# A change to a kernel

A Trainium2 kernel in raw Bass. Each change is traced through the code before it is run; then its result is given, and at the end why.

## The inputs

From the reference program:

~~~python
D_MODEL = 1024
BATCH = 1
SEQ = 256
DEPTH = 2
N_A_LAYERS = (DEPTH + 1) // 2
N_B_LAYERS = DEPTH // 2
DIFF_HEAD_DIM = 64
DIFF_V_DIM = 2 * DIFF_HEAD_DIM
DIFF_HEADS = D_MODEL // DIFF_V_DIM
MOBA_HEAD_DIM = 64
MOBA_HEADS = D_MODEL // MOBA_HEAD_DIM
MOBA_BLOCK = 256
MOBA_TOPK = 3
D_FF = 4 * D_MODEL
REL_BUCKETS = 32
REL_MAX_DIST = 128
REL_HEADS = 2 * DIFF_HEADS
Q_BLOCK = 128
DEEPNORM_ALPHA = (2 * DEPTH) ** 0.25
DEEPNORM_BETA = (8 * DEPTH) ** -0.25
LN_EPS = 1e-5
N_MIXERS = 2
N_HEADS = 16
HEAD_DIM = 64
ATTN_WIDTH = N_HEADS * HEAD_DIM
NSA_KV_GROUPS = 4
NSA_Q_PER_GROUP = N_HEADS // NSA_KV_GROUPS
CMP_BLOCK = 32
CMP_STRIDE = 16
CMP_HIDDEN = 2 * HEAD_DIM
SLC_BLOCK = 64
SLC_TOPK = 16
WINDOW = 512
FORCE_SCORE = 1.0e4
NSA_IN_COLS = ATTN_WIDTH + 6 * NSA_KV_GROUPS * HEAD_DIM + 3 * N_HEADS
FOX_IN_COLS = 3 * ATTN_WIDTH + N_HEADS
FOX_F_BIAS_INIT = 3.0
ROPE_THETA = 10000.0
PEER_HEADS = 8
PEER_N_KEYS = 128
PEER_N_EXPERTS = PEER_N_KEYS * PEER_N_KEYS
def setup_inputs(seed=0):
    out = dict(first_inputs(seed))
    for name, value in second_inputs(seed + 1).items():
        if name != "x":
            out[name + "_2"] = value
    return out
def setup_inputs(seed=0):
    import zlib
    import numpy as np
    out = dict(_drawn_inputs(seed))
    spreads = {}
    factors = {'lam_a': 8.0,
     'subln_a': 8.0,
     'l0_attn_norm_2': 6.565,
     'l0_cmp_pe_k_2': 8.0,
     'l0_cmp_pe_v_2': 8.0,
     'l0_ffn_norm_2': 8.0,
     'l0_peer_wq_2': 3.946,
     'l0_peer_keys_2': 3.954,
     'l0_peer_u_2': 4.386,
     'l0_peer_v_2': 3.958,
     'l1_attn_norm_2': 6.081,
     'l1_f_bias_2': 4.15,
     'l1_ffn_norm_2': 8.0,
     'l1_peer_wq_2': 4.276,
     'l1_peer_keys_2': 4.287,
     'l1_peer_u_2': 4.701,
     'l1_peer_v_2': 4.228,
     'final_norm_2': 2.791}
    for name, (base, spread) in spreads.items():
        noise = np.random.default_rng([zlib.crc32(name.encode()), seed]).standard_normal(out[name].shape)
        drawn = base * np.exp(spread * noise) if base else spread * noise
        out[name] = __import__('jax').numpy.asarray(drawn.astype(out[name].dtype))
    for name, factor in factors.items():
        out[name] = (out[name] * factor).astype(out[name].dtype)
    return out
~~~

## The kernel

This version passes the check below. Parts that the changes do not touch are left out, as marked.

~~~python
from contextlib import ExitStack
import math
import numpy as np
import concourse.bass as bass
from concourse import mybir
F32 = mybir.dt.float32
F32R = mybir.dt.float32r
U32 = mybir.dt.uint32
ALU = mybir.AluOpType
ACT = mybir.ActivationFunctionType
AX = mybir.AxisListType
P = 128
SEQ = 256
TILES = SEQ // P
D = 1024
# ... lines 16 to 19 left out
HD = 64
# ... lines 21 to 35 left out
P_HEADS, N_KEYS, TOPK = 8, 128, 16
SLOTS = P_HEADS * TOPK
RING = 8
# ... lines 39 to 45 left out
FIRST = {name: SEQUENCE.index(name) for name in SEQUENCE}
CMP, NSA_OUT, WQ0, FOX, WQ1 = (N_PANELS + n for n in (0, 4, 6, 10, 18))
SLICE = 4
TICKS = SLOTS // SLICE
WINDOWS = [(layer, t) for layer in range(2) for t in range(TILES)]
# ... lines 51 to 55 left out
SOURCES = ("selected", "window")
# ... lines 57 to 59 left out
          ["H0", "S0a", "S0b", "!E0"],
          ["H1", "S1a", "S1b", "P0a", "!E1", "B0", "B1"],
          ["H2", "G0", "G1", "S2a", "S2b", "P1a", "O0", "!E2", "C0"],
          ["H3", "S3a", "S3b", "P2a", "O1", "!E3"],
          ["G2", "c0", "S4a", "S4b", "P3a", "O2", "!m", "!E4", "!x", "G3"],
          ["S5a", "S5b", "P4a", "O3", "!n", "!E5", "C1"],
          ["S6a", "S6b", "P5a", "O4", "!E6", "X0"],
          ["S7a", "S7b", "P6a", "O5", "!E7", "e0", "e1"],
          ["P7a", "O6"], ["O7"],
          ["o0", "o1"], ["u0", "u1", "!r"], ["e2", "e3", "D1", "E1"]]
def nsa_plan(t):
    plan = []
    for i in range(NSA_BATCHES + 2):
        names = in_batch("S", t, i) if i < NSA_BATCHES else []
        names = names + ([f"O{i - 2}"] if i >= 2 else [])
        names = names + (in_batch("P", t, i - 1) if 1 <= i <= NSA_BATCHES else [])
        plan.append((6 + i, names))
    return plan + [(16, ["o0", "o1"]), (17, ["u0"]), (18, ["u1"])]
def fox_plan(t):
    plan = [(2, ["x0", "x1"]), (3, ["f", "q0"]), (4, ["q1", "Q0"]), (5, ["c", "k0", "Q1"]),
            (6, ["k1", "K0"]), (7, ["v0", "K1"]), (8, ["v1"])]
    for i in range(BATCHES + 2):
        names = in_batch("S", t, i) if i < BATCHES else []
        names = names + ([f"O{i - 2}"] if i >= 2 else [])
        names = names + (in_batch("P", t, i - 1) if 1 <= i <= BATCHES else [])
        plan.append((9 + i, names))
    return plan + [(15, ["o0", "o1"]), (16, ["u0"]), (17, ["u1"])]
def added_late(plan):
    return sorted([(tick + 1 + (name[0] in "fu"), name) for tick, names in plan for name in names], key=lambda m: m[0])
LATE_ROUTE = [(20, ["y0", "y1"]), (21, ["w0"]), (22, ["W0", "w1", "s0"]), (23, ["W1", "w2", "s1"]),
# ... lines 90 to 96 stand in the diff
NUMBER = {key: n for n, key in enumerate(ORDER)}
N_MIDDLE = sum(key[0] == "middle" for key in ORDER)
BANK = [FRONT_BANKS[n % len(FRONT_BANKS)] if n < N_MIDDLE else SHADOW_BANKS[n % len(SHADOW_BANKS)]
        for n in range(len(ORDER))]
def held_before(n, bank):
    return max((m for m in range(n) if BANK[m] == bank), default=None)
def by_dve(key):
    return key[1][0] in ("TGCceSOu" if key[0] == "middle" else "fSOu")
EMPTIED = {key: sum(by_dve(k) == by_dve(key) for k in ORDER[:n + 1]) for n, key in enumerate(ORDER)}
WEIGHTS = {"w": 0, "i": 0, "q": 0, "k": 2, "v": 4, "u": 6}
USES = [key for key in ORDER if key[1][0] in "wqkvuH" or key[1] == "i0"]
LAST_USE = {("route00", "i0"): ("route00", "i1")}
SOFTENED = [(stage, int(name[1])) for stage, name in ORDER if name[0] == "O"]
NORM_NUMBER = {("nsa", 0): 1, ("nsa", 1): 2, ("fox", 0): 3, ("ffn1", 0): 4, ("fox", 1): 5, ("ffn1", 1): 6}
def panel_source(key):
    stage, name = key
    if name[0] == "H":
        return CMP + int(name[1])
    if stage in ("middle", "nsa1"):
        return NSA_OUT + int(name[1])
# ... lines 117 to 127 stand in the diff
def pieces_before(window):
    return sum(len(pieces) for pieces in CHOSEN[:window])
def piece_of(window, slot):
    return pieces_before(window) + sum(first * TOPK <= slot for first, _ in CHOSEN[window])
LAST_ROUND, WIDE = (len(WINDOWS) - 1) * SLOTS, 2 * RING
def v_place(n):
    return n % RING if n < LAST_ROUND else (n - LAST_ROUND) % WIDE
def v_landings(n):
    if n < LAST_ROUND:
        return n // RING + 1
    return (n - LAST_ROUND) // WIDE + 1 + (LAST_ROUND // RING if v_place(n) < RING else 0)
# ... lines 139 to 144 stand in the diff
          "cbias": TILES * CW, "cmask": TILES * CW, "bdmask": 8, "iota": TOPK}
C_AT = {}
_at = 0
for _n, _w in CONSTS.items():
    C_AT[_n] = (_at, _w)
    _at += _w
C_COLS = _at
SMALL = {"wgate": KT * 48, "w2k": GROUPS * 2 * HD, "w2v": GROUPS * HD, "pe": 2 * GROUPS * CMP_KT,
         "wf": KT * HEADS}
S_AT = {}
_at = 0
for _n, _w in SMALL.items():
    S_AT[_n] = (_at, _w)
    _at += _w
S_COLS_SMALL = _at
Z_WORDS = 17408
def shape_constants():
    c = np.zeros((P, C_COLS), np.float32)
    def put(name, a):
        at, w = C_AT[name]
        a = np.asarray(a, np.float32).reshape(a.shape[0], -1)
        c[:a.shape[0], at:at + w] = a
    q = np.arange(P)
    put("ident", np.eye(P))
    first = np.where(q[None, :] <= q[:, None], 0.0, NEG)
    second = np.where(np.arange(SEQ)[None, :] <= q[:, None] + P, 0.0, NEG)
    put("causal", np.concatenate([first, second], 1))
    put("upto", np.stack([(t * P + q)[:, None] <= np.arange(SEQ)[None, :] for t in range(TILES)], 1))
    half = HD // 2
    inv = np.power(np.float32(10000.0), -np.arange(half, dtype=np.float32) / np.float32(half)).astype(np.float32)
# ... lines 175 to 218 left out
def over(base, dims):
    return bass.AP(base.tensor, base.offset, [list(base.ap[0])] + [list(d) for d in dims])
def build(nc, x, panels, gains, consts, line_consts, rel_bias, lam, subln, small, fbias, keys, u0, v0, u1, v1, out,
# ... lines 222 to 224 left out
    with ExitStack() as ctx:
        def sb(name, shape, dt=F32):
            return ctx.enter_context(nc.sbuf_tensor(name, shape, dt))
        def sem(name):
            return ctx.enter_context(nc.semaphore(name))
# ... lines 230 to 244 left out
        gate_w = sb("gate_w", [P, TILES, SLOTS])
        experts = sb("experts", [P, TILES, SLOTS], U32)
        zero = sb("zero", [P, P])
        hdot = sb("hdot", [P, TILES, SLOTS])
        wslot = sb("wslot", [P, RING])
        ksc = sb("ksc", [P, 2 * P_HEADS, N_KEYS])
# ... lines 251 to 327 left out
        top_i = z(2, P_HEADS, TOPK)
        best = z(P_HEADS, TOPK)
        pos = z(SLOTS, dt=U32)
        pos_f = z(2, SLOTS)
        pick = z(2, SLOTS)
# ... lines 333 to 335 left out
        vrow = [z(D) for _ in range(RING)]
        diag = [z(P) for _ in range(RING)]
        z = Cut(0, ring.rearrange("p s d -> p (s d)"))
        vrow += [z(D) for _ in range(WIDE - RING)]
# ... lines 340 to 347 left out
        keysT = z(2 * P_HEADS, N_KEYS)
# ... lines 349 to 351 left out
        wqT = scratch.rearrange("p (a b) -> p a b", a=2 * P_HEADS)
        eq = scratch.rearrange("p (a b) -> p a b", a=SLOTS)
# ... lines 354 to 400 left out
        pt_ready = sem("pt_ready")
        o_done = sem("o_done")
        o_read = sem("o_read")
        up_done = sem("up_done")
        hid_ready = sem("hid_ready")
        hidt_done = sem("hidt_done")
        hidt_ready = sem("hidt_ready")
        down_done = sem("down_done")
        roped = sem("roped")
        twinned = sem("twinned")
        gate_logits = sem("gate_logits")
        xt_all_ready = sem("xt_all_ready")
        gate_exps_ready = sem("gate_exps_ready")
        v_kept = sem("v_kept")
        cmp_logits = sem("cmp_logits")
        cmp_exps = sem("cmp_exps")
        cmp_ready = sem("cmp_ready")
        bank_filled = sem("bank_filled")
        act_emptied = sem("act_emptied")
        dve_emptied = sem("dve_emptied")
        xn_ready = sem("xn_ready")
        folded = sem("folded")
        gate_in = sem("gate_in")
        gate_log = sem("gate_log")
        logf_ready = sem("logf_ready")
        peak_ready = sem("peak_ready")
        soft_ready = sem("soft_ready")
        gates_ready = sem("gates_ready")
        final_ready = sem("final_ready")
        u_landed = [sem(f"u_landed{s}") for s in range(RING)]
# ... lines 431 to 436 stand in the diff
        diag_ready = sem("diag_ready")
        waits_passed = sem("waits_passed")
        PRIMED = [qk_done, s_done, s_read, pt_done, o_done, o_read, pt_ready, qk_ready]
        AHEAD = 2
        class Phases:
            def __init__(self, eng):
                self.eng, self.n = eng, 0
            def __call__(self):
                self.n += 1
                self.eng.drain().then_inc(phase_end, 1)
                self.eng.wait_ge(phase_end, 4 * self.n)
        def apart(eng, *waits):
            for s, value in waits:
                eng.wait_ge(s, value)
            eng.sem_inc(waits_passed, 1)
        class Ticks:
            def __init__(self, steps):
                self.steps, self.at = steps, next(steps, None)
            def upto(self, tick):
                while self.at is not None and self.at <= tick:
                    self.at = next(self.steps, None)
        def merged(stages):
            due = [(next(steps), n, steps) for n, steps in enumerate(stages)]
            while due:
                tick, n, steps = min(due, key=lambda d: d[:2])
                yield tick
                after = next(steps, None)
                due = [d for d in due if d[1] != n] + ([] if after is None else [(after, n, steps)])
        def shadow_bank(key):
            return ps[:, BANK[NUMBER[key]], :]
# ... lines 467 to 486 left out
        def _(sp):
            sp.dma_start(h[:, :, :], x.rearrange("(t p) d -> p t d", p=P)).then_inc(first_loaded, 16)
            sp.wait_ge(first_loaded, 16 * 5)
            def load(n, half, slot):
                at = slice(half * PANEL // 2, (half + 1) * PANEL // 2)
                sp.dma_start(ring[:, slot, at], panels[n, :, at]).then_inc(landed[slot][half], 16)
# ... lines 493 to 519 left out
        def _(pe):
            phase = Phases(pe)
            mm, tr = nc.tensor.matmul, nc.tensor.transpose
            def transposed(turn, t):
                src = {"h": h, "xn": xn, "o": o}[TURNED[turn]]
                for kt in range(KT):
                    if NORMED[turn] and kt % 4 == 0:
                        pe.wait_ge(normed, 2 * TILES * sum(n is not None for n in NORMED[:turn]) + 2 * t + kt // 4 + 1)
# ... lines 528 to 548 left out
            def project(first, split, count, done):
                def one(i2, u, leads=False):
                    slot = (first + u) % 2
                    parts = ring_hi[:, slot, :], ring_lo[:, slot, :]
# ... lines 553 to 578 left out
            def project_out(first, done):
                for t in range(TILES):
                    for u in range(2):
                        slot = (first + u) % 2
                        parts = ring_hi[:, slot, :], ring_lo[:, slot, :]
# ... lines 584 to 600 left out
            def narrow(w, cols):
                pe.wait_ge(xt_all_ready, 1)
                for t in range(TILES):
                    for k in range(KT):
                        last = mm(ps[:, 4 + t, 0:cols], xT_all[:, k, t * P:(t + 1) * P], w[:, k * cols:(k + 1) * cols],
                                  start=k == 0, stop=k == KT - 1)
                last.then_inc(gate_logits, 1)
            def attend(call):
# ... lines 609 to 619 left out
                def scores(i, u):
                    p = i * 2 + (base + u)
                    apart(pe, (qk_ready, p + (AHEAD + 1)), (s_read, p + AHEAD))
                    for m in range(2):
                        own = slice(m * HD, (m + 1) * HD)
                        q, k = qkT[u][own, 0:SEQ], qkT[u][own, SEQ + CW:]
# ... lines 626 to 661 left out
            def mlp(layer):
# ... lines 663 to 665 left out
                def parts_of(rel):
                    slot = (first + rel) % 2
                    return ring_hi[:, slot, :], ring_lo[:, slot, :]
# ... lines 669 to 719 left out
                        turn_hidden(MLP_CH - 1)
                pe.wait_ge(hidt_ready, base + MLP_CH)
                for n in range(2):
                    for k in range(4):
                        if n == 0:
                            split_step(2 * MLP_CH - 1, 0, k)
                        last = block(2 * MLP_CH - 1, hT[1], k, 0, n, stop=k == 3)
                    last.then_inc(down_done, 1)
                for k in range(4):
                    for n in range(2):
                        last = block(2 * MLP_CH - 2, hT[0], k, 1, n)
                    if k % 2 == 1:
                        last.then_inc(panel_used, 1)
                for n in range(2):
                    if n == 1 and SKEWED[turns + 1]:
                        transposed(turns + 1, 0)
                    for k in range(4):
                        last = block(2 * MLP_CH - 1, hT[1], k, 1, n, stop=k == 3)
                    last.then_inc(down_done, 1)
                pe.drain().then_inc(panel_used, 2)
            def bank(key):
                last = held_before(NUMBER[key], BANK[NUMBER[key]])
                if last is not None:
                    emptied(pe, ORDER[last])
                return shadow_bank(key)
            def late_panel(key):
                n = N_PANELS + USES.index(key)
                pe.wait_ge(landed[n % 2][0], 16 * (n // 2 + 1))
                return ring[:, n % 2, :]
# ... lines 749 to 761 stand in the diff
                for k in range(4):
                    last = tr(to[:, k * P:(k + 1) * P], src[:, (4 * b + k) * P:(4 * b + k + 1) * P], ident)
                last.then_inc(bank_filled, 1)
            def turn_projected(key, blocks):
                emptied(pe, (key[0], key[1].lower()))
                to = bank(key)
                for j in range(4):
                    last = tr(to[:, j * P:(j + 1) * P], blocks[:, j, :], ident)
                last.then_inc(bank_filled, 1)
            def project_late(key):
                w, to = late_panel(key), bank(key)
                for k in range(KT):
                    last = mm(to, tokT[:, k, :], w[:, k * NC:(k + 1) * NC], start=k == 0, stop=k == KT - 1)
                last.then_inc(bank_filled, 1)
            def route(stage, layer, t, begin, plan):
                for tick, names in plan:
                    yield begin + tick
                    for name in names:
                        key = stage, name
                        if name[0] == "y":
                            pe.wait_ge(xn_ready, NORM_NUMBER[("nsa", "ffn1")[layer], t])
                            turn_half(key, xn[:, t, :])
                        elif name[0] == "i":
                            emptied(pe, (stage, "y1"))
                            w, b, to = late_panel((stage, "i0")), int(name[1]), bank(key)
                            for k in range(KT):
                                at = k * NC + b * NC // 2
                                last = mm(to[:, 0:NC // 2], tokT[:, k, :], w[:, at:at + NC // 2], start=k == 0, stop=k == KT - 1)
                            last.then_inc(bank_filled, 1)
# ... lines 791 to 828 left out
            def nsa_batch(key):
# ... lines 830 to 832 left out
                if kind == "S":
                    emptied(pe, ("middle", f"E{t}"))
                    m, keys_of, to = "ab".index(key[1][2]), (t + 1) * P, bank(key)
                    own = slice(m * HD, (m + 1) * HD)
                    for j in range(BATCH // 2):
                        last = mm(to[:, j * keys_of:(j + 1) * keys_of], turned_q[t][own, g * BATCH // 2 + j, :],
                                  turned_k[own, source, g, 0:keys_of], start=True, stop=True)
# ... lines 840 to 934 left out
            def fox_scores(key, t):
                b, m, keys = int(key[1][1]), "ab".index(key[1][2]), (t + 1) * P
                own, to = slice(m * HD, (m + 1) * HD), bank(key)
                for j in range(BATCH // 2):
                    pair = b * BATCH // 2 + j
                    at, one = to[:, j * keys:(j + 1) * keys], m * HD + 2 * pair + m
                    mm(at, qT[own, pair, :], kT[own, pair, 0:keys], start=True, stop=False)
                    last = mm(at, over(ident[own, one:one + 1], [[0, P]]), cT[own, 0:keys], start=False, stop=True)
# ... lines 943 to 987 left out
            def beside():
                for stage, begin, plan in STAGES:
                    if stage == "middle":
                        yield from middle(stage, begin, plan)
                    elif stage == "nsa1":
# ... lines 993 to 1024 left out
            for tick in range(len(WINDOWS) * TICKS):
# ... lines 1026 to 1028 left out
        def _(act):
# ... lines 1030 to 1035 left out
            def upper(first, rel, i4=0, steps=range(CHUNKS)):
                slot = (first + rel) % 2
                for c in steps:
                    if c % 2 == 0:
                        act.wait_ge(landed[slot][c // 2], i4 * 8 + 16 * ((first + rel) // 2 + 1))
                    copy(ring_hi[:, slot, c * CH:(c + 1) * CH],
                         ring[:, slot, c * CH:(c + 1) * CH]).then_inc(hi_ready, 1)
# ... lines 1043 to 1148 left out
                def evict_hidden(j, to):
                    act.wait_ge(hidt_done, j + (base + 1))
                    copy(to[:, 0], ps[:, 6:8, :].rearrange("p a (b c) -> p (a b) c", b=2))\
                        .then_inc(hidt_hi, 1)
                relu(0, 0, 0)
                upper(first, 1)
                relu(1, 0, 0)
                square()
                with act.Fori(0, MLP_CH - 2) as j:
                    evict_hidden(j, hT[0])
                    relu(0, j + 1, j * 2 + 1)
                    upper(first, 2, j * 2)
                    relu(1, j + 1, j * 2 + 1)
                    square()
                    upper(first, 3, j * 2)
                j = MLP_CH - 2
                evict_hidden(j, hT[0])
                relu(0, j + 1, j * 2 + 1)
                upper(first, 2 * j + 2)
                relu(1, j + 1, j * 2 + 1)
                square()
                upper(first, 2 * j + 3, steps=[0, 1])
                evict_hidden(j + 1, hT[1])
                upper(first, 2 * j + 3, steps=[2, 3])
            def expert_gates(tick):
                t, slot = tick // TICKS % TILES, tick % TICKS * SLICE
                cols = hdot[:, t, slot:slot + SLICE]
                act.wait_ge(u_used, (tick + 1) * SLICE)
                f(cols, cols, ACT.Gelu_apprx_tanh)
                act.drain()
# ... lines 1179 to 1188 stand in the diff
                        act.wait_ge(v_used, v_before(n) + 1)
                    f(diag[v_place(n)], ident, ACT.Copy, scale=own[:, s:s + 1]).then_inc(diag_ready, 1)
            def load_late_gain(name):
                src = bass.AP(gains.tensor, {"fox": 10, "ffn1": 11, "final": 12}[name] * D, [[0, P], [1, D]])
                act.dma_start(late_gain[name], src).then_inc(late_gain_landed[name], 16)
            def copy_bank(key, to, src):
                filled(act, key)
                copy(to, src).then_inc(act_emptied, 1)
            def fours(key):
                return shadow_bank(key).rearrange("p (a b) -> p a b", a=4)
            def root():
                nonlocal roots
                f(stat[:, 56:57], zero[:, 0:1], ACT.Sqrt)
                roots += 1
                act.wait_ge(squares_ready, roots)
                f(stat[:, 0:1], stat[:, 16:17], ACT.Sqrt).then_inc(root_ready, 1)
            def gate_exps(window, piece):
                lo, hi = CHOSEN[window][piece]
                act.wait_ge(logits_ready, pieces_before(window) + piece + 1)
                f(best[:, lo:hi], best[:, lo:hi], ACT.Exp).then_inc(exps_ready, 1)
            def route(stage, layer, t, begin, plan):
                moments = [(begin + tick + (begin + tick >= 0), names) for tick, names in plan]
                if stage == "route00":
                    names = plan[0][1]
                    at = names.index("s1") + 1
                    moments = [(begin, names[:at] + ["g0"] + names[at:])]
                moments += [(chosen_at(stage, begin, piece), [f"g{piece}"])
                            for piece in range(stage == "route00", len(CHOSEN[TILES * layer + t]))]
                for tick, names in sorted(moments, key=lambda m: m[0]):
                    yield tick
                    for name in names:
                        key, i = (stage, name), int(name[1])
                        if name == "y0":
                            if stage == "route00":
# ... lines 1223 to 1230 left out
                        elif name[0] in "wW":
                            if stage == "route01" and name == "w0":
# ... lines 1233 to 1255 left out
            def middle(stage, begin, plan):
                yield begin
                act.wait_ge(gate_logits, 1)
                f(gates[:, :, :], ps[:, 4:6, 0:3 * HEADS], ACT.Exp, scale=-1.0).then_inc(gate_exps_ready, 1)
# ... lines 1260 to 1302 left out
            def fox(stage, t, begin, plan):
                yield begin + 1
                root()
                for tick, name in added_late([(tick, [n for n in names if n[0] != "u"]) for tick, names in plan]):
                    yield begin + tick
                    for name in (name,):
# ... lines 1309 to 1311 left out
                        elif kind == "f":
                            act.wait_ge(gate_in, t + 1)
                            f(zf[:, 1, t, :], zf[:, 1, t, :], ACT.Exp, scale=-1.0)
# ... lines 1315 to 1333 left out
            def beside():
                return merged([middle(stage, begin, plan) if stage == "middle" else
                               nsa(stage, begin, plan) if stage == "nsa1" else
# ... lines 1337 to 1386 left out
            for tick in range(len(WINDOWS) * TICKS):
# ... lines 1388 to 1391 left out
        def _(dve):
            phase = Phases(dve)
            v = nc.vector
            def inverse_roots(at, n):
# ... lines 1396 to 1405 left out
                v.tensor_scalar(r, r, -0.5, 1.5, ALU.mult, ALU.add)
# ... lines 1407 to 1409 left out
            def residual(source, t, n):
# ... lines 1411 to 1416 left out
                v.scalar_tensor_tensor(out=a, in0=a, scalar=ALPHA, in1=b, op0=ALU.mult, op1=ALU.add)
                dve.drain()
                v.bn_stats(bstat[:, t, n, :], a)
            def variance(t):
# ... lines 1421 to 1423 left out
                v.tensor_scalar(stat[:, 16 + t:17 + t], stat[:, 49 + 2 * t:50 + 2 * t], LN_EPS, None, ALU.add)\
# ... lines 1425 to 1427 left out
            def normalize(t, norm, kinds):
# ... lines 1429 to 1433 left out
                for half in range(2):
                    at = slice(half * NC, (half + 1) * NC)
                    last = v.scalar_tensor_tensor(out=h[:, t, at], in0=h[:, t, at], scalar=stat[:, t:t + 1], in1=b[:, at],
                                                  op0=ALU.mult, op1=ALU.add)
# ... lines 1438 to 1442 left out
                v.tensor_tensor_reduce(out=o[:, t, :], in0=h[:, t, :], in1=h[:, t, :], scale=1.0, scalar=0.0,
                                       op0=ALU.mult, op1=ALU.add, accum_out=stat[:, t:t + 1])
                dve.drain()
                v.tensor_scalar(stat[:, 16 + t:17 + t], stat[:, t:t + 1], 1.0 / D, RMS_EPS, ALU.mult, ALU.add)\
# ... lines 1447 to 1460 left out
            def attend(call):
                base, kind = PAIRS * call, KIND[call]
                def soften(i, u):
                    p = i * 2 + (base + u)
                    apart(dve, (pt_done, p + (AHEAD - 1)), (s_done, p + (AHEAD + 1)))
                    v.scalar_tensor_tensor(out=S[u], in0=ps[:, 2:4, 0:S_COLS], scalar=SCALE,
                                           in1=bias[:, bass.ds(i * 4 + 2 * u, 2), :], op0=ALU.mult, op1=ALU.add)\
# ... lines 1468 to 1472 left out
                def finish(i, u):
# ... lines 1474 to 1482 left out
                    if kind == "diff":
# ... lines 1484 to 1487 left out
                        v.tensor_tensor(o[:, :, bass.ds(at, P)], over(otmp[u], [[P, TILES], [1, P]]),
                                        over(otmp[u][:, 2 * P:4 * P], [[P, TILES], [1, P]]), ALU.add).then_inc(o_read, 1)
                        dve.drain()
                        for t in range(TILES):
                            a = o[:, t, at:at + P]
                            v.tensor_tensor_reduce(out=otmp[u][:, t * P:(t + 1) * P], in0=a, in1=a, scale=1.0, scalar=0.0,
                                                   op0=ALU.mult, op1=ALU.add,
# ... lines 1495 to 1513 left out
            def lower(name, rel, i2=0, steps=range(CHUNKS)):
                slot = (FIRST[name] + rel) % 2
                for c in steps:
                    dve.wait_ge(hi_ready, i2 * CHUNKS + (CHUNKS * (FIRST[name] + rel) + c + 1))
                    at = slice(c * CH, (c + 1) * CH)
                    v.tensor_tensor(ring_lo[:, slot, at], ring[:, slot, at], ring_hi[:, slot, at].bitcast(F32),
# ... lines 1520 to 1580 left out
            def rotate(t, at, heads):
# ... lines 1582 to 1592 left out
                v.tensor_tensor(every(pj[:, t, at:], HD), every(rot[0], HD), every(rot[1], HD), ALU.add).then_inc(roped, 1)
                dve.drain()
            def rank_head(head, scores):
# ... lines 1596 to 1605 left out
                v.tensor_tensor(cd, over(kv, [[1, TOPK], [0, TOPK]]), over(kv[:, 1, :], [[0, TOPK], [1, TOPK]]), ALU.add)
# ... lines 1607 to 1609 left out
                v.tensor_copy(over(top_i[:, 0, bass.ds(head, 1), :], [[SLOTS, 2], [1, TOPK]]), ki)
# ... lines 1611 to 1619 left out
                v.tensor_copy(over(best[:, bass.ds(head, 1), :], [[1, TOPK]]), cv)
                dve.drain()
                v.tensor_copy(pos[:, bass.ds(head * TOPK, TOPK)], ci)
            def choose(t, first_head, last_head):
# ... lines 1624 to 1631 left out
                for c in range(2):
# ... lines 1633 to 1640 left out
                    v.tensor_reduce(pick[:, c, at], eq_at, AX.X, ALU.add)
                    dve.drain()
                v.scalar_tensor_tensor(out=experts[:, t, at], in0=pick[:, 0, at], scalar=float(N_KEYS),
                                       in1=pick[:, 1, at], op0=ALU.mult, op1=ALU.add).then_inc(routed, 1)
            def gate_logits(lo, hi):
                v.tensor_copy(pos_f[:, 0, lo:hi], over(best[:, lo:hi], [[TOPK, hi - lo]]))
                dve.drain()
                v.tensor_tensor(best[:, lo:hi], best[:, lo:hi], over(pos_f[:, 0, lo:hi], [[1, hi - lo], [0, TOPK]]),
                                ALU.subtract).then_inc(logits_ready, 1)
            def gate_norm(window, piece):
                t, (lo, hi) = window % TILES, CHOSEN[window][piece]
                dve.wait_ge(exps_ready, pieces_before(window) + piece + 1)
                v.tensor_reduce(pos_f[:, 0, lo:hi], best[:, lo:hi], AX.X, ALU.add)
                dve.drain()
                v.reciprocal(pos_f[:, 1, lo:hi], pos_f[:, 0, lo:hi])
                dve.drain()
                v.tensor_tensor(over(gate_w[:, t, lo * TOPK:], [[TOPK, hi - lo], [1, TOPK]]), best[:, lo:hi],
                                over(pos_f[:, 1, lo:hi], [[1, hi - lo], [0, TOPK]]), ALU.mult).then_inc(gates_ready, 1)
                dve.drain()
            def expert_dots(tick):
                t = tick // TICKS % TILES
                if tick == 0:
                    for b in (6, 7):
                        emptied(dve, ORDER[held_before(len(ORDER), b)])
                if tick % TICKS == 0:
                    dve.drain()
                    for c in range(2):
                        v.tensor_copy(dotted[:, c, :], xn[:, t, c * NC:(c + 1) * NC])
                    dve.drain()
                for n in range(tick * SLICE, (tick + 1) * SLICE):
                    s, slot = n % RING, n % SLOTS
                    dve.wait_ge(u_landed[s], 16 * (n // RING + 1))
                    row = over(urow[s], [[NC, 2], [1, NC]])
# ... lines 1674 to 1682 stand in the diff
            def norm_late(t, g, to_sem):
                v.tensor_tensor_reduce(out=mix, in0=h[:, t, :], in1=h[:, t, :], scale=1.0, scalar=0.0,
                                       op0=ALU.mult, op1=ALU.add, accum_out=stat[:, 0:1])
                dve.drain()
                v.tensor_scalar(stat[:, 16:17], stat[:, 0:1], 1.0 / D, RMS_EPS, ALU.mult, ALU.add)\
                    .then_inc(squares_ready, 1)
                inverse_roots(0, 1)
                if g == "ffn0":
                    dve.wait_ge(gain_landed[1], 16 * 3)
                else:
                    dve.wait_ge(late_gain_landed[g], 16)
                v.scalar_tensor_tensor(out=xn[:, t, :], in0=h[:, t, :], scalar=stat[:, 0:1], in1=late_gain[g],
                                       op0=ALU.mult, op1=ALU.mult).then_inc(to_sem, 1)
                dve.drain()
            def route(stage, layer, t, begin, plan):
                window = TILES * layer + t
                for head in range(P_HEADS):
                    yield ranked_at(stage, begin, head)
                    emptied(dve, (stage, f"t{head}" if stage == "route00" and head < 2 else f"s{head // 2}"))
                    rank_head(head, ksc[:, 2 * head:2 * head + 2, :])
                    dve.drain()
                    for piece, (lo, hi) in enumerate(CHOSEN[window]):
                        if hi == head + 1:
                            yield chosen_at(stage, begin, piece)
                            choose(t, lo, hi)
                            gate_logits(lo, hi)
                            gate_norm(window, piece)
            def soften(key):
                t, i, depth = block_of(key)
                keys_of = (t + 1) * P
# ... lines 1713 to 1717 left out
                v.scalar_tensor_tensor(out=a, in0=over(shadow_bank(key), [[keys_of, heads], [1, keys_of]]),
                                       scalar=SCALE,
                                       in1=over(const("causal")[:, t * P:], [[0, heads], [1, keys_of]]),
                                       op0=ALU.mult, op1=ALU.add).then_inc(dve_emptied, 1)
# ... lines 1722 to 1725 left out
            def add_batch(key):
# ... lines 1727 to 1740 left out
                for j in range(BATCH):
                    own = slice(j * HD, (j + 1) * HD)
                    last = v.scalar_tensor_tensor(out=acc[:, own], in0=shadow_bank(key)[:, own], scalar=share[:, j:j + 1],
                                                  in1=acc[:, own], op0=ALU.mult, op1=ALU.add)
                last.then_inc(dve_emptied, 1)
            def add_out(key):
# ... lines 1747 to 1749 left out
                v.tensor_tensor(a, shadow_bank(key), a, ALU.add).then_inc(dve_emptied, 1)
# ... lines 1751 to 1755 left out
            def cmp_shares():
# ... lines 1757 to 1761 left out
                v.tensor_reduce(zf[:, 0], cmp_s, AX.X, ALU.add)
# ... lines 1763 to 1771 left out
            def middle(stage, begin, plan):
# ... lines 1773 to 1778 left out
                v.tensor_scalar(gates[:, :, :], gates[:, :, :], 1.0, None, ALU.add)
# ... lines 1780 to 1782 left out
                for tick, names in plan:
                    yield begin + tick
                    for name in names:
                        key, kind, i = (stage, name), name[0], int(name[1]) if name[1].isdigit() else 0
                        if kind == "T":
                            filled(dve, key)
                            for half in range(2):
                                own = slice(half * HD, (half + 1) * HD)
                                last = v.tensor_tensor(over(blk[i][own], [[CW, 2], [2 * CW, CMP_KT], [1, N_CMP]]),
                                                       over(shadow_bank(key)[own, half:], [[SEQ, 2], [2, CMP_KT], [CMP_STRIDE, N_CMP]]),
                                                       over(sw("pe")[own, 2 * i * CMP_KT:], [[CMP_KT, 2], [1, CMP_KT], [0, N_CMP]]),
                                                       ALU.add)
# ... lines 1795 to 1805 left out
                        elif name == "C0":
                            filled(dve, key)
                            for m in range(2):
                                own = slice(m * HD, (m + 1) * HD)
                                last = v.tensor_copy(kcT[own, :, m, :], shadow_bank(key)[own, 0:GROUPS * CW]
# ... lines 1811 to 1821 left out
                        elif kind == "c":
                            filled(dve, key)
                            for t in range(TILES):
                                last = v.scalar_tensor_tensor(
# ... lines 1826 to 1828 left out
                                    op0=ALU.mult, op1=ALU.add)
# ... lines 1830 to 1835 left out
                        elif kind == "e":
                            filled(dve, key)
                            a = gathered_mix[i // 2][:, i % 2 * NC:(i % 2 + 1) * NC]
                            if i // 2 == 0:
                                dve.drain()
                                v.tensor_tensor(a, shadow_bank(key), a, ALU.add).then_inc(dve_emptied, 1)
# ... lines 1842 to 1864 left out
            def fox(stage, t, begin, plan):
# ... lines 1866 to 1868 left out
                for tick, name in added_late(plan):
                    yield begin + tick
                    for name in (name,):
                        key, kind, i = (stage, name), name[0], int(name[1]) if len(name) > 1 else 0
                        if kind == "f":
                            a, b = zf[:, 0, t, :], zf[:, 1, t, :]
                            filled(dve, key)
                            v.tensor_tensor(a, shadow_bank(key)[:, 0:HEADS], fb_row[:, :], ALU.add).then_inc(dve_emptied, 1)
# ... lines 1877 to 1905 left out
            def beside():
                return merged([middle(stage, begin, plan) if stage == "middle" else
                               nsa(stage, begin, plan) if stage == "nsa1" else
# ... lines 1909 to 1912 left out
            for (step, arg), meets in zip(SCHEDULE, MEETS):
# ... lines 1914 to 1922 left out
                elif step == "lines":
                    for k in range(2):
                        a = lam_row[:, 2 * k * HD:(2 * k + 1) * HD]
                        v.tensor_tensor_reduce(out=a, in0=a, in1=lam_row[:, (2 * k + 1) * HD:(2 * k + 2) * HD],
                                               scale=1.0, scalar=0.0, op0=ALU.mult, op1=ALU.add,
                                               accum_out=stat[:, 60 + k:61 + k])
                    dve.wait_ge(line_done, 1)
                    v.tensor_tensor(lines, ps[0:HEADS, 0, 0:LINE], linemask, ALU.add).then_inc(lines_ready, 1)
                elif step == "lambda":
                    v.tensor_tensor(stat[:, 62:63], stat[:, 61:62], stat[:, 60:61], ALU.subtract)
                    dve.drain()
                    v.tensor_scalar(stat[:, 62:63], stat[:, 62:63], -LAM_INIT, None, ALU.add)
                    dve.drain()
                elif step == "attend":
                    attend(arg)
                elif step == "heads":
                    dve.drain()
                    v.tensor_scalar(stat[:, 16:32], stat[:, 0:16], 1.0 / (2 * HD), LN_EPS, ALU.mult, ALU.add)\
                        .then_inc(squares_ready, 1)
                    inverse_roots(0, HEADS)
                    v.tensor_scalar(stat[:, 0:16], stat[:, 0:16], 1.0 - LAM_INIT, None, ALU.mult)
                    dve.drain()
                    scale_heads(0)
                elif step == "turn":
                    lower_turned(turns)
                    if NORMED[turns] not in (None, "heads"):
                        norms += len(NORMED[turns][1])
                    turns += 1
                elif step == "dense":
                    dense(arg, done)
                    done += WIDTH[arg]
                elif step == "norm":
                    for n in range(2):
                        residual(arg[0], 0, n)
                    variance(0)
                    normalize(0, norms, arg[1])
                    residual(arg[0], 1, 0)
                elif step == "mlp":
                    mlp(arg)
                    mlps += 1
                if meets:
                    phase()
            steps = Ticks(beside())
            steps.upto(-1)
# ... lines 1967 to 1972 stand in the diff
        def _(pool):
            phase = Phases(pool)
            g = nc.gpsimd
            def stage_pairs(call):
                base, kind = PAIRS * call, KIND[call]
                with pool.Fori(0, PAIRS // 2) as i:
                    for u in range(2):
                        p = i * 2 + (base + u)
                        apart(pool, (s_done, p + (AHEAD - 1)))
                        g.tensor_copy(stage[u][:, :, 0, :], pj[:, :, bass.ds(i * (2 * P) + u * P, P)])
                        last = g.tensor_copy(stage[u][:, :, 1, :], pj[:, :, bass.ds(i * (2 * P) + (D + u * P), P)])
                        last.then_inc(staged, 1)
            def gather_u(tick):
                layer, t = WINDOWS[tick // TICKS]
                for n in range(tick * SLICE, (tick + 1) * SLICE):
                    s, slot = n % RING, n % SLOTS
                    if n >= RING:
                        pool.wait_ge(u_used, n - RING + 1)
                    g.indirect_dma_start(out=urow[s], out_offset=None, in_=(u0, u1)[layer],
                                         in_offset=bass.IndirectOffsetOnAxis(ap=experts[:, t, slot:slot + 1], axis=0))\
                        .then_inc(u_landed[s], 16)
            def gather_v(tick):
                layer, t = WINDOWS[tick // TICKS]
                for n in range(tick * SLICE, (tick + 1) * SLICE):
                    s, slot = v_place(n), n % SLOTS
                    if v_before(n) is None:
                        filled(pool, ("route11", "w3"))
                    elif n >= RING:
                        pool.wait_ge(v_used, v_before(n) + 1)
                    g.indirect_dma_start(out=vrow[s], out_offset=None, in_=(v0, v1)[layer],
                                         in_offset=bass.IndirectOffsetOnAxis(ap=experts[:, t, slot:slot + 1], axis=0))\
                        .then_inc(v_landed[s], 16)
            for (step, arg), meets in zip(SCHEDULE, MEETS):
                if step == "attend":
                    stage_pairs(arg)
                elif step == "dense" and arg == "in0":
                    for slot in range(2):
                        pool.wait_ge(landed[slot][1], 16)
# ... lines 2011 to 2035 left out
            pool.wait_ge(proj_read, 2 * AHEAD + 2 * sum(WIDTH.values()))
            g.tensor_copy(kept_v, over(pj[:, 1, KV_AT + 3 * GROUPS * HD:], [[2 * GROUPS * HD, 2], [1, GROUPS * HD]]))\
                .then_inc(v_kept, 1)
            for tick in range(-1, len(WINDOWS) * TICKS):
                after = tick + 1
                if after < len(WINDOWS) * TICKS:
                    pool.wait_ge(routed, piece_of(after // TICKS, after % TICKS * SLICE))
# ... lines 2043 to 2045 left out
def kernel(**inputs):
# ... lines 2047 to 2085 left out
    keys = np.stack([a[f"l{n}_peer_keys_2"].reshape(2 * P_HEADS, N_KEYS, P).transpose(2, 0, 1).reshape(P, -1)
# ... lines 2087 to 2102 left out
~~~

## The check

Each version is built for the chip and then run in the instruction-level simulator with its race detector on. The run must end, and the outputs must be finite and agree with the reference within bounds. A version can fail by a data race, a semaphore race, a deadlock, NaN or inf, wrong values, a read of memory that it has not written, or a refusal by the build. The simulator fills memory that was never written with NaN and refuses most reads of bytes that still belong to an earlier tile.

## Change 1, to the kernel above

~~~diff
--- before.py
+++ after.py
@@ -90,7 +90,7 @@
               (24, ["W2", "w3", "s2"]), (25, ["W3"]), (26, ["s3"])]
 STAGES = [("middle", -20, list(enumerate(MIDDLE))),
           ("route00", -1, [(0, ["y0", "y1", "i0", "j0", "t0", "i1", "j1", "t1", "w1", "w2", "W1", "s1", "w3", "W2", "s2", "W3", "s3"])]),
-          ("nsa1", 0, nsa_plan(1)), ("route01", 1, LATE_ROUTE),
+          ("nsa1", 4, nsa_plan(1)), ("route01", 5, LATE_ROUTE),
           ("fox0", TICKS, fox_plan(0)), ("route10", TICKS, LATE_ROUTE),
           ("fox1", 2 * TICKS, fox_plan(1)), ("route11", 2 * TICKS, LATE_ROUTE)]
 ORDER = [(stage, name) for stage, _, plan in STAGES for _, names in plan for name in names if name[0] != "!"]
@@ -117,11 +117,11 @@
     base = {"route0": WQ0, "route1": WQ1}.get(stage[:-1], FOX)
     return base + WEIGHTS[name[0]] + int(name[1])
 LATE_RANKS = [24, 25, 26, 27, 35, 36, 37, 38]
-CHOSEN = [[(0, 1), (1, 3), (3, P_HEADS)]] + [[(0, P_HEADS // 2), (P_HEADS // 2, P_HEADS)]] * 3
-CHOICES = {"route00": [-1, 1, 7], "route01": [28, 40], "route10": [28, 40], "route11": [28, 40]}
+CHOSEN = [[(0, 1), (1, 3), (3, 5), (5, P_HEADS)]] + [[(0, P_HEADS // 2), (P_HEADS // 2, P_HEADS)]] * 3
+CHOICES = {"route00": [-1, 1, 4, 9], "route01": [28, 40], "route10": [28, 40], "route11": [28, 40]}
 def ranked_at(stage, begin, head):
     if stage == "route00":
-        return [-1, -1, 0, 2, 3, 4, 5, 6][head]
+        return [-1, -1, 0, 2, 3, 6, 7, 8][head]
     return begin + LATE_RANKS[head]
 def chosen_at(stage, begin, piece):
     return (0 if stage == "route00" else begin) + CHOICES[stage][piece]
@@ -139,6 +139,10 @@
 def v_before(n):
     m = n - LAST_ROUND
     return n - RING if m < RING else n - WIDE if m >= WIDE else None
+LAST_ROWS = len(WINDOWS) * SLOTS - 2 * SLICE
+SUMMED = list(range(LAST_ROWS + 1, LAST_ROWS + 2 * SLICE, 2))
+def by_pe(n):
+    return n + 1 - sum(m <= n for m in SUMMED)
 CHUNKS = 4
 CH = PANEL // CHUNKS
 CONSTS = {"ident": P, "causal": S_COLS, "upto": TILES * SEQ, "rcos": TILES * HD, "rsin": TILES * HD,
@@ -431,6 +435,7 @@
         v_landed = [sem(f"v_landed{s}") for s in range(WIDE)]
         u_used = sem("u_used")
         v_used = sem("v_used")
+        last_weights_ready = sem("last_weights_ready")
         routed = sem("routed")
         logits_ready = sem("logits_ready")
         exps_ready = sem("exps_ready")
@@ -749,13 +754,15 @@
             def expert_slice(tick):
                 for n in range(tick * SLICE, (tick + 1) * SLICE):
                     slot, s = n % SLOTS, v_place(n)
+                    if n in SUMMED:
+                        continue
                     if slot == 0 and n > 0:
                         pe.wait_ge(folded, n // SLOTS)
                     pe.wait_ge(v_landed[s], 16 * v_landings(n))
-                    pe.wait_ge(diag_ready, n + 1)
+                    pe.wait_ge(diag_ready, by_pe(n))
                     for c in range(2):
                         last = mm(ps[:, c, :], diag[s], vrow[s][:, c * NC:(c + 1) * NC],
-                                  start=slot == 0, stop=slot == SLOTS - 1)
+                                  start=slot == 0, stop=slot == SLOTS - 1 or n == SUMMED[-1] - 1)
                     last.then_inc(v_used, 1)
             def turn_half(key, src):
                 to, b = bank(key), int(key[1][1])
@@ -1179,10 +1186,14 @@
                 act.wait_ge(gates_ready, piece_of(tick // TICKS, slot))
                 own = wslot[:, tick % 2 * SLICE:(tick % 2 + 1) * SLICE]
                 for s in range(SLICE):
-                    f(own[:, s:s + 1], cols[:, s:s + 1], ACT.Copy, scale=gate_w[:, t, slot + s:slot + s + 1])
+                    last = f(own[:, s:s + 1], cols[:, s:s + 1], ACT.Copy, scale=gate_w[:, t, slot + s:slot + s + 1])
+                if tick * SLICE >= LAST_ROWS:
+                    last.then_inc(last_weights_ready, 1)
                 act.drain()
                 for s in range(SLICE):
                     n = tick * SLICE + s
+                    if n in SUMMED:
+                        continue
                     if v_before(n) is None:
                         filled(act, ("route11", "w3"))
                     elif n >= RING:
@@ -1674,9 +1685,16 @@
                     v.tensor_tensor_reduce(out=row, in0=row, in1=dotted, scale=1.0, scalar=0.0,
                                            op0=ALU.mult, op1=ALU.add, accum_out=hdot[:, t, slot:slot + 1])\
                         .then_inc(u_used, 1)
+            def sum_row(n):
+                a, weight = h[:, n // SLOTS % TILES, :], n % (2 * SLICE)
+                dve.wait_ge(last_weights_ready, 1 + (n - LAST_ROWS) // SLICE)
+                dve.wait_ge(v_landed[v_place(n)], 16 * v_landings(n))
+                dve.drain()
+                v.scalar_tensor_tensor(out=a, in0=vrow[v_place(n)], scalar=wslot[:, weight:weight + 1], in1=a,
+                                       op0=ALU.mult, op1=ALU.add)
             def fold(window):
                 t = window % TILES
-                dve.wait_ge(v_used, SLOTS * (window + 1))
+                dve.wait_ge(v_used, by_pe(SLOTS * (window + 1) - 1))
                 a = over(h[:, t, :], [[NC, 2], [1, NC]])
                 v.tensor_tensor(a, ps[:, 0:2, :], a, ALU.add).then_inc(folded, 1)
                 dve.drain()
@@ -1967,6 +1985,9 @@
             for tick in range(len(WINDOWS) * TICKS):
                 expert_dots(tick)
                 steps.upto(tick)
+            for n in SUMMED:
+                sum_row(n)
+            dve.drain()
             fold(3)
             norm_late(1, "final", final_ready)
         @block.gpsimd
~~~

### Trace

1. The hunks in order.
 - STAGES: `("nsa1", 4, …)` replaces begin 0, and `("route01", 5, LATE_ROUTE)` replaces begin 1. Touched: the ticks at which each engine takes those steps.
 - CHOSEN and CHOICES for window 0 go from three pieces to four; `ranked_at` for route00 becomes `[-1, -1, 0, 2, 3, 6, 7, 8]`. Touched: counts of `routed`, `logits_ready`, `exps_ready`, `gates_ready`.
 - New names `LAST_ROWS`, `SUMMED`, `by_pe`.
 - New semaphore `last_weights_ready`.
 - PE `expert_slice` skips summed rows, waits `diag_ready` at `by_pe(n)`, and moves the last `stop`.
 - ACT increments `last_weights_ready` and builds no diag for summed rows.
 - DVE gains `sum_row` (h, vrow, wslot); `fold` waits on a smaller `v_used`.
 - The DVE loop end runs `sum_row` four times, a drain, then `fold(3)`.

2. Numbers first. SLOTS = 8*16 = 128, SLICE = 4, TICKS = 32, and WINDOWS has 4 entries, so window w covers ticks 32w to 32w+31. LAST_ROUND = 384, WIDE = 16, LAST_ROWS = 512 - 8 = 504, SUMMED = 505, 507, 509, 511.

3. Does the order in which PE fills banks still match ORDER? ORDER is built from STAGES by list position and by plan, not by begin, so NUMBER and BANK stand. nsa1 last fills at 4+18 = 22; route01 fills from 5+20 = 25 to 5+26 = 31; fox0 starts at 32+2 = 34. The stages stay disjoint and in the same sequence, so the fill order agrees with NUMBER.

4. Does window 0's new split reach the gathers in time? Pieces are heads 0, 1-2, 3-4, 5-7, chosen at -1, 1, 4, 9. In `DVE route`, head 2 is ranked at 0 and its piece is yielded at 1; head 4 is ranked at 3, piece at 4; head 7 at 8, piece at 9. The first slots needed are 16 (tick 4), 48 (tick 12) and 80 (tick 20). On the gather side, `piece_of(0, 48)` = 3 and `piece_of(0, 80)` = 4. All are in time. ACT's `gate_exps` takes the four pieces by the same `chosen_at`, with piece 0 through the name "g0" as before.

5. Does window 1 still get its first piece in time? `route01` is layer 0, t 1, so window = 1, with pieces (0, 4) and (4, 8). DVE's `ranked_at` gives begin + LATE_RANKS: 29, 30, 31, 32 for heads 0 to 3. After head 3, `hi == head + 1` holds and the generator yields `chosen_at` = 5 + 28 = 33. Only after that yield does `choose(t, lo, hi)` run, which carries `.then_inc(routed, 1)`. Before the change these were 25 to 28 and 29.

6. When does the step labelled 33 run on DVE? The printed loop is `for tick in range(...): expert_dots(tick); steps.upto(tick)`. `Ticks.upto` advances only while `self.at <= tick`, and `merged` yields a tick before running the body that belongs to it. So `choose` for window 1 is in the DVE stream after `expert_dots(33)`; even head 3's ranking, labelled 32, is behind `expert_dots(32)`.

7. What does `expert_dots(32)` need? Its first row is n = 128, s = 0: `dve.wait_ge(u_landed[0], 16 * (128 // 8 + 1))` = 272, that is, the seventeenth gather into slot 0. Rows 0, 8, ..., 120 give sixteen gathers, 256. The seventeenth is row 128 itself, from `gather_u(32)`.

8. What holds that gather on Pool? At tick 31, after = 32 and `pool.wait_ge(routed, piece_of(1, 0))`. `pieces_before(1)` is now 4 and one piece of window 1 starts at slot 0, so the wait is for 5. Window 0 contributes 4 increments, and the only printed increment of `routed` is in `choose`. The fifth comes from the step labelled 33. Lines around 2043 are left out, but the row address comes from `experts[:, 1, 0:1]`, which that same `choose` writes, so an earlier gather could not stand in.

9. Could another engine break the loop? DVE waits on `u_landed[0]` reaching 272; Pool waits on `routed` reaching 5; the increment of `routed` stands later in DVE's own stream. The Trainium skill's PSUM page calls the VectorE queue strict FIFO, so the later `choose` cannot pass the waiting dot. The call that hands begin to DVE's `route` stands in left-out lines; the printed sibling numbers fit it unshifted: route10, begin 32, chooses at 60 for a window starting at 64, and the old route01 chose at 29 for 32. With begin 5 the choice falls two dots too late. This is a closed cycle on every schedule.

10. The second piece, for completeness: 5 + 40 = 45, before tick 48 where slot 64 starts. That one would be in time.

11. Do the PE and ACT counts for the summed tail agree? `by_pe` gives 505, 506, 507, 508 for rows 504, 506, 508, 510; ACT skips the same rows, so `diag_ready` reaches those values. `fold(3)` waits 512 - 4 = 508, the number of PE rows. Earlier folds wait 128, 256, 384. Row 510 carries `stop`.

12. Can skipped `v_used` increments starve a ring reuse? The greatest `v_before` is 511 - 16 = 495, wait 496, below the first skipped row 505. No.

13. Does `sum_row` read what it should? Row 505: place 121 % 16 = 9, landings 121 // 16 + 1 = 8, wait 128; row 511: place 15, also 128. Weight columns are 1, 3, 5, 7; ACT tick 126 writes columns 0-3, tick 127 columns 4-7, and the waits are 1, 1, 2, 2. The increment sits on the fourth weight op of an in-order engine, and no later tick rewrites wslot. h tile is 511 // 128 % 2 = 1, the tile of `fold(3)`. A drain precedes each add and the fold. Operands are all in SBUF from partition 0, so the quadrant warning for VectorE does not apply. This tail is sound but lies past the stall.

14. Weighing: the summed tail and the four-piece split hold up. The shifted `route01` makes VectorE wait at tick 32 for expert rows whose indices it computes itself at step 33, with GpSimd held at `routed` >= 5. Nothing found before that point fails, so the forecast is a deadlock at the start of window 1.

Verdict before the run: it deadlocks (chance of passing: 4 in 100).

### Result

The version deadlocked.

~~~text
DeadlockException: Deadlock detected!
simulate(): machine quiescent with 16 timeline(s) still parked — deadlock:
  core 0 I-11895: parked on SemWait { wait: SyncWait { sync_type: semaphore, id: 168, ant_name: Some("u_landed0"), wait_mode: sem_ge_imm, wait_value: Some(272), wait_reg: None }, receive_overhead_ns: 7 }
  core 0 I-143: parked on SemWait { wait: SyncWait { sync_type: semaphore, id: 156, ant_name: Some("bank_filled"), wait_mode: sem_ge_imm, wait_value: Some(143), wait_reg: None }, receive_overhead_ns: 0 }
  core 0 I-14884: parked on SemWait { wait: SyncWait { sync_type: semaphore, id: 195, ant_name: Some("routed"), wait_mode: sem_ge_imm, wait_value: Some(5), wait_reg: None }, receive_overhead_ns: 8 }
  core 0 I-4030: parked on SemWait { wait: SyncWait { sync_type: semaphore, id: 180, ant_name: Some("v_landed4"), wait_mode: sem_ge_imm, wait_value: Some(256), wait_reg: None }, receive_overhead_ns: 12 }
[cut]
~~~

## Why change 1 failed

Another version passed the same check. Against the failing version:

~~~diff
--- before.py
+++ after.py
@@ -90,7 +90,7 @@
               (24, ["W2", "w3", "s2"]), (25, ["W3"]), (26, ["s3"])]
 STAGES = [("middle", -20, list(enumerate(MIDDLE))),
           ("route00", -1, [(0, ["y0", "y1", "i0", "j0", "t0", "i1", "j1", "t1", "w1", "w2", "W1", "s1", "w3", "W2", "s2", "W3", "s3"])]),
-          ("nsa1", 4, nsa_plan(1)), ("route01", 5, LATE_ROUTE),
+          ("nsa1", 0, nsa_plan(1)), ("route01", 1, LATE_ROUTE),
           ("fox0", TICKS, fox_plan(0)), ("route10", TICKS, LATE_ROUTE),
           ("fox1", 2 * TICKS, fox_plan(1)), ("route11", 2 * TICKS, LATE_ROUTE)]
 ORDER = [(stage, name) for stage, _, plan in STAGES for _, names in plan for name in names if name[0] != "!"]
@@ -117,11 +117,11 @@
     base = {"route0": WQ0, "route1": WQ1}.get(stage[:-1], FOX)
     return base + WEIGHTS[name[0]] + int(name[1])
 LATE_RANKS = [24, 25, 26, 27, 35, 36, 37, 38]
-CHOSEN = [[(0, 1), (1, 3), (3, 5), (5, P_HEADS)]] + [[(0, P_HEADS // 2), (P_HEADS // 2, P_HEADS)]] * 3
-CHOICES = {"route00": [-1, 1, 4, 9], "route01": [28, 40], "route10": [28, 40], "route11": [28, 40]}
+CHOSEN = [[(0, 1), (1, 3), (3, P_HEADS)]] + [[(0, P_HEADS // 2), (P_HEADS // 2, P_HEADS)]] * 3
+CHOICES = {"route00": [-1, 1, 7], "route01": [28, 40], "route10": [28, 40], "route11": [28, 40]}
 def ranked_at(stage, begin, head):
     if stage == "route00":
-        return [-1, -1, 0, 2, 3, 6, 7, 8][head]
+        return [-1, -1, 0, 2, 3, 4, 5, 6][head]
     return begin + LATE_RANKS[head]
 def chosen_at(stage, begin, piece):
     return (0 if stage == "route00" else begin) + CHOICES[stage][piece]
~~~

Moving `("route01", 5, LATE_ROUTE)` shifts window 1's first selection from 1 + 28 = 29 to 5 + 28 = 33. DVE runs `expert_dots(tick)` and then `steps.upto(tick)`, so `choose`, the only printed line with `.then_inc(routed, 1)`, comes after `expert_dots(32)` and `expert_dots(33)` in DVE's stream.

`expert_dots(32)` begins with row 128, slot 0, and waits `u_landed0` for 16 * (128 // 8 + 1) = 272, the first wait in the message. Row 128 is gathered by Pool. At tick 31 Pool waits for `routed` at `piece_of(1, 0)` = 4 + 1 = 5, the message's third wait. Window 0 supplies four increments; the fifth stands behind DVE's own wait. DVE and Pool wait on each other for ever.

The `v_landed4` wait of 256 fits row 124 (124 // 8 + 1 = 16), whose gather is likely queued behind Pool's wait. `bank_filled` is likely a follower too.

The repair's `("nsa1", 0, nsa_plan(1)), ("route01", 1, LATE_ROUTE),` puts the choice back at 29, ahead of the dots of tick 32. That cures the cycle. The repair also undoes the four-piece split, which changes Pool's wait from 5 to 4 and is not part of the cycle. The deciding rule is the code's own wait order, with the skill's strict FIFO for VectorE. By the same wait order a chip should hang too; that was not run.

The trace in hindsight. The forecast was right. Steps 5 to 9 decided it, and the message prints both waits they derived, 272 and 5. 

Step 8 leaned on left-out lines for the order of Pool's wait and gather, and step 9 on the left-out call that passes begin; the two printed waits bear both out.

The failing run passed Pool's `routed` waits for window 0 and stopped at the wait for 5, so step 4's in-time finding holds in the simulator. The summed tail of steps 11 to 13 stands unchanged in the version that passed, so the check accepts it; a chip run of it is not run.

To carry over. When a change moves a stage's begin tick, recompute the tick at which each product for the next window is issued, and compare it with the first wait in the same engine's stream that depends, through another engine, on that product.
